# A change to a kernel

A Trainium2 kernel in Tile. Each change is traced through the code before it is run; then its result is given, and at the end why.

## The inputs

From the reference program:

~~~python
D_MODEL = 1024
BATCH = 1
SEQ = 1024
DEPTH = 1
DEC_BATCH = 8
DEC_SEQ = 8
PAST_LEN = 4096
PAGE_SIZE = 128
HEAD_DIM = 64
ATTN_W = D_MODEL // 2
CONV_W = D_MODEL // 4
POOL_W = D_MODEL - ATTN_W - CONV_W
MIX_W = ATTN_W + CONV_W + POOL_W
N_Q_HEADS = ATTN_W // HEAD_DIM
N_KV_HEADS = 2
Q_PER_KV = N_Q_HEADS // N_KV_HEADS
KV_W = N_KV_HEADS * HEAD_DIM
N_BRANCH = 3
CONV_HEADS = CONV_W // HEAD_DIM
CONV_K = 3
CONV_BUF = CONV_K - 1
POOL_WINDOWS = (2, 4, 8, 16)
POOL_GROUPS = len(POOL_WINDOWS)
POOL_GW = POOL_W // POOL_GROUPS
POOL_BUF = max(POOL_WINDOWS) - 1
CMP_BLOCK = 32
CMP_STRIDE = 16
SLC_BLOCK = 64
N_SLC = 16
WINDOW = 512
SLC_QBLOCK = 64
WIN_QBLOCK = 128
FFN_HIDDEN = -(-(8 * D_MODEL) // (3 * 256)) * 256
IN_WIDTHS = (ATTN_W,) + (KV_W,) * 6 + (N_Q_HEADS * N_BRANCH,) + (CONV_W,) * 3 + (POOL_W,)
IN_W = sum(IN_WIDTHS)
IN_SPLITS = tuple(np.cumsum(IN_WIDTHS)[:-1].tolist())
EPS = 1e-6
NEG = -1e30
FORCE = 1e4
ATTN_SCALE = HEAD_DIM ** -0.5
~~~

The reference program's inputs, by name, type and shape:

~~~text
x_prompt: float32 [1, 1024, 1024]
x_sample: float32 [8, 8, 1024]
cache_nsa_kv: float32 [1, 320, 128, 4, 2, 64]
state_win_kv: float32 [1, 8, 512, 2, 2, 64]
state_conv: float32 [1, 8, 2, 256]
state_pool: float32 [1, 8, 15, 256]
page_table: int32 [8, 32]
c_prompt: float32 [1, 1024]
c_sample: float32 [8, 1024]
norm_mix: float32 [1, 1024]
norm_ffn: float32 [1, 1024]
w_ada: float32 [1, 1024, 6144]
b_ada: float32 [1, 6144]
w_in: float32 [1, 1024, 2328]
w_out: float32 [1, 1024, 1024]
q_norm: float32 [1, 64]
k_norm: float32 [1, 3, 64]
cmp_pe: float32 [1, 2, 32, 64]
cmp_w1: float32 [1, 2, 2048, 64]
cmp_w2: float32 [1, 2, 64, 64]
conv_w: float32 [1, 3, 256]
conv_bias: float32 [1, 256]
pool_w: float32 [1, 4, 64, 64]
pool_scale: float32 [1, 256]
w_up: float32 [1, 1024, 5632]
w_down: float32 [1, 2816, 1024]
~~~

## The kernel

This version passes the check below. Parts that the changes do not touch are left out, as marked.

~~~python
from contextlib import ExitStack
import concourse.bass as bass
import concourse.tile as tile
from concourse import mybir
from concourse._compat import with_exitstack
F32 = mybir.dt.float32
F32R = mybir.dt.float32r
BF16 = mybir.dt.bfloat16
I32 = mybir.dt.int32
AF = mybir.ActivationFunctionType
OP = mybir.AluOpType
AX = mybir.AxisListType
PSUM = bass.MemoryType.PSUM
DRAM = bass.MemoryType.DRAM
P = 128
D = 1024
KT = D // P
SEQ = 1024
NB = 8
NT = 8
NS = NB * NT
T = SEQ + NS
CHUNKS = [(0, 384), (384, 384), (768, 320)]
HID = 2816
NH = HID // P
PAGES = 32
NPOOL = 320
PAST = 4096
NCMP = 255
# ... lines 30 to 35 stand in the diff
    "yT": (P, KT, T),
    "kcvcT": (P, 2, T),
    "kskwT": (P, 2, T),
    "vtok": (9, P, 256),
    "winKV": (NB, P, 4, 256),
    "convP": (P, 2, 2),
    "convS": (P, 2, NB, 2),
    "poolP": (P, 2, 15),
    "poolS": (P, 2, NB, 15),
}
class Kernel:
    def __init__(self, ctx, tc, ins, outs):
        self.ctx, self.tc, self.nc, self.i, self.o = ctx, tc, tc.nc, ins, outs
        self.ps_ctx = None
        self.t = {"pe": 0.0, "act": 0.0, "dve": 0.0, "pool": 0.0, "dma": 0.0}
        self.table = None
        self.tasks = []
    def use(self, eng, cost, ready=0.0, table=None):
        if table is not None and table != self.table:
            self.table = table
            cost += 1.3
        self.t[eng] = max(self.t[eng], ready) + cost
        return self.t[eng]
    def spawn(self, prio, gen):
        self.tasks.append([prio if callable(prio) else lambda: prio, 0.0, gen])
    def run(self, *tasks):
        for prio, gen in tasks:
# ... lines 63 to 72 stand in the diff
                self.tasks.remove(task)
    def hold(self, test):
        n = 0
        while not test():
            n += 1
            assert n < 100000
            yield self.t["pe"] + 0.25
    def ready(self, tag):
        return min(self.free[tag]) if self.free[tag] else self.t["pe"] + 0.25
    def take(self, tag):
        f = self.free[tag]
        f.remove(min(f))
        return self.bank(tag)
    def give(self, tag, t):
        self.free[tag].append(t)
    def bank_of(self, tag):
        while not self.free[tag] or min(self.free[tag]) > self.t["pe"]:
            yield self.ready(tag)
        return self.take(tag)
    def mm(self, out, lhsT, rhs, start, stop):
# ... lines 93 to 110 left out
    def evac(self, out, in_, n, ready=None):
        r = self.t["pe"] if ready is None else ready
# ... lines 113 to 117 left out
    def split(self, hi, lo, src, n, ready=0.0, eng=None):
        self.nc.scalar.activation(hi, src, AF.Copy)
        r = self.use("act", 0.09 + n * 0.00084, ready)
        (eng or self.nc.vector).tensor_tensor(lo, src, hi.bitcast(F32), op=OP.subtract)
# ... lines 122 to 131 left out
    def pool(self, name, side="right", **kw):
        return self.tc.tile_pool(name=name, bufs=1, side=side, reuse_waits="tile", **kw)
    def constants(self):
        nc, i = self.nc, self.i
        c = self.ctx.enter_context(self.pool("const", "left"))
        self.c = c
        self.dram = self.ctx.enter_context(self.tc.tile_pool(name="dram", bufs=1, space=DRAM))
# ... lines 139 to 142 left out
        self.pt = c.tile([1, NB * PAGES], I32, name="pt")
# ... lines 144 to 265 left out
    def ada_rounds(self, pool, rs, bufs, eng, tag, margin=0.0):
# ... lines 267 to 270 left out
        def load(i):
            if i < len(steps):
# ... lines 273 to 275 left out
                for g in range(4):
                    t = pool.tile([P, KT // 2, P], F32, name="wada", bufs=bufs)
                    eng.dma_start(t, self.i["wada"][r * 4 + g, :, kh * 4:kh * 4 + 4, hf * P:(hf + 1) * P])
                    W[i].append(t)
                W[i].append(self.use("dma", 2.9, self.t["pe"]) + 2.5)
# ... lines 281 to 315 left out
    def square_sum(self, pool, ss, x, k, n, ready):
# ... lines 317 to 319 left out
        r = self.use("act", 0.09 + n * 0.00084, ready, table="silu")
# ... lines 321 to 324 left out
    def modulate(self, pool, x, c0, n, s, sh, hi, lo, ss, at, tag="b"):
# ... lines 326 to 335 left out
        for k in range(KT):
# ... lines 337 to 339 left out
            if np_ < n:
                v = t[:, np_:n].rearrange("p (b t) -> p b t", t=NT)
                nc.vector.tensor_tensor(v, v, s[:, k, 1:9][:, :, None].to_broadcast([P, NB, NT]), op=OP.mult)
                nc.vector.tensor_tensor(v, v, sh[:, k, 1:9][:, :, None].to_broadcast([P, NB, NT]), op=OP.add)
# ... lines 344 to 346 left out
            at[k] = self.split(hi[:, k, :n], lo[:, k, :n], t[:, :n], n, r)
            if k % 2:
                yield self.t["dve"] - 1.0
    def norm_load(self, pool, c):
# ... lines 351 to 353 left out
        return x, self.use("dma", n * 4096 / 363e3, self.t["pe"]) + 2.0
# ... lines 355 to 360 left out
    def compress_setup(self, pool):
        nc = self.nc
        self.w1 = self.stream_tile()
        w1 = self.w1.rearrange("p a (b m) -> p (a b) m", m=P)
        self.w1 = w1
        nc.sync.dma_start(w1, self.i["w1"].rearrange("p v k m -> p (v k) m"))
        for x in range(2):
            self.compress_load(x)
        yield self.use("dma", 2.9, self.t["pe"]) + 2.5
        acc = yield from self.bank_of("b")
        for kv in range(2):
            for k in range(KT):
                self.mm(acc[:, 2 * kv:2 * kv + 2], w1[:, kv * KT + k, :], self.pe[:, kv, k, :], k == 0, k == KT - 1)
        pa = pool.tile([P, 4], F32, name="pe_a")
        nc.vector.tensor_copy(pa, acc[:, 0:4])
        self.give("b", self.use("dve", 0.1, self.t["pe"]))
        self.pec = self.c.tile([P, 1], F32, name="pec")
        pv = pool.tile([P, 1], F32, name="pe_v")
        nc.vector.tensor_copy(pv[0:64], pa[64:128, 1:2])
        nc.vector.tensor_copy(pv[64:128], pa[0:64, 3:4])
        nc.vector.tensor_tensor(self.pec[0:64], pa[0:64, 0:1], pv[0:64], op=OP.add)
        nc.vector.tensor_tensor(self.pec[64:128], pa[64:128, 2:3], pv[64:128], op=OP.add)
# ... lines 383 to 390 stand in the diff
        for eng, et, a, m in ((nc.sync, E.SP, 0, n - share), (nc.gpsimd, E.Pool, n - share, share)):
            if m:
                _, regs = nc.values_load_multi_w_load_instructions(
                    self.pt[0:1, b * PAGES + p0 + a:b * PAGES + p0 + a + m], engines=[et], min_val=0,
# ... lines 395 to 402 stand in the diff
            self.raw[i] = (t, self.gather(t, "cacheA", i // 4, i % 4 * 8, 8, 3))
    def compress(self, pool, batches, ahead):
        nc = self.nc
        last = batches[-1] * 4 + 3 + ahead
        yield from self.hold(lambda: self.ada_loaded >= 8)
# ... lines 408 to 413 stand in the diff
            for half in range(2):
                uv = (yield from self.bank_of("S")).rearrange("p (v n) -> p v n", v=2)
                for q in range(2):
                    i = b * 4 + half * 2 + q
                    self.compress_load(i)
                    t, at = self.raw[i]
                    yield at
                    rv = t.rearrange("p n (v k c) -> p v k n c", v=2, k=KT)
                    for kv in range(2):
                        for k in range(KT):
                            self.mm(uv[:, kv, q * 128:(q + 1) * 128], self.w1[:, kv * KT + k, :], rv[:, kv, k],
                                    k == 0, k == KT - 1)
                    del self.raw[i]
                    if i + 2 <= last:
                        self.compress_load(i + 2)
                src = uv.rearrange("p v (n g c) -> p v g n c", g=2, c=8)
                dst = slice(half * 16, half * 16 + 16)
                for g in range(2):
                    vg = vt.rearrange("p g (n c) -> p g n c", c=8)[:, g, dst]
                    nc.scalar.activation(vg[0:64], src[64:128, 0, g], AF.Copy)
                    nc.scalar.activation(vg[64:128], src[0:64, 1, g], AF.Copy)
                    pg = pre.rearrange("p g (n c) -> p g n c", c=8)[:, g, dst]
                    nc.vector.tensor_copy(pg[0:64], src[0:64, 0, g])
                    nc.vector.tensor_copy(pg[64:128], src[64:128, 1, g])
                r = max(self.use("act", 0.7, self.t["pe"]), self.use("dve", 0.8, self.t["pe"]))
                self.give("S", r)
            self.spawn(0, self.compress_post(pool, b, vt, pre, r))
    def compress_post(self, pool, b, vt, pre, r):
        nc = self.nc
        nc.vector.tensor_tensor(pre[:, :, 0:255], pre[:, :, 0:255], vt[:, :, 1:256], op=OP.add)
        r = self.use("dve", 0.7, r)
        nc.scalar.activation(vt, pre, AF.Silu, bias=self.pec[:, 0:1])
        yield self.use("act", 0.7, r, table="silu") + 0.2
        o = []
        for t in self.cmp_tags:
            o.append((yield from self.bank_of(t)))
        for kv in range(2):
# ... lines 451 to 456 stand in the diff
        nc.vector.tensor_copy(vc, o[1][:, 0:256])
        self.use("dve", 0.35, self.t["pe"])
        ko = pool.tile([P, 256], F32, name="ko")
        nc.scalar.activation(ko, o[0][:, 0:256], AF.Copy)
        r = self.use("act", 0.55, self.t["pe"])
        for t in self.cmp_tags:
            self.give(t, r)
        yield r + 0.2
        m = yield from self.bank_of(self.cmp_tags[0])
        self.mm(m[:, 0:256], self.mean_h, sq, True, True)
        for h in range(2):
            self.tr(m[:, 256 + h * P:256 + (h + 1) * P], vc[:, h * P:(h + 1) * P])
        kv = pool.tile([P, 2, 256], F32, name="kvo")
        nc.vector.tensor_copy(kv[:, :, P:2 * P], m[:, 256:512].rearrange("p (h d) -> p h d", h=2))
        self.use("dve", 0.35, self.t["pe"])
        nc.scalar.activation(sq, m[:, 0:256], AF.Sqrt, bias=self.eps[:, 0:1])
        r = self.use("act", 0.4, self.t["pe"], table="sqrt")
        self.give(self.cmp_tags[0], r)
        nc.vector.reciprocal(sq, sq)
        nc.vector.scalar_tensor_tensor(kv[:, :, 0:P], ko.rearrange("p (h c) -> p h c", h=2),
# ... lines 477 to 480 left out
        self.cmp_done = b + 1
    def weights(self, pool, srcs, bufs=2, raw_bufs=2, lo_eng=None):
        nc = self.nc
        st = {"l": 0, "s": 0, "g": 0, "raw": {}, "hl": {}}
        def load():
            i = st["l"]
            if i < len(srcs):
                t = pool.tile([P, D], F32, name="w_raw", bufs=raw_bufs)
                nc.sync.dma_start(t, srcs[i])
                st["raw"][i] = (t, self.use("dma", 1.45, self.t["pe"]) + 2.0)
                st["l"] += 1
        def split():
            i = st["s"]
            if i < len(srcs):
                if i >= st["l"]:
                    load()
                t, at = st["raw"].pop(i)
                hi = pool.tile([P, D], F32R, name="w_hi", bufs=bufs)
                lo = pool.tile([P, D], F32R, name="w_lo", bufs=bufs)
                r = self.split(hi, lo, t, D, at, lo_eng)
                v = lambda a: a.rearrange("p (k m) -> p k m", m=P)
                st["hl"][i] = (v(hi), v(lo), r)
                st["s"] += 1
        def get():
            i = st["g"]
            if i >= st["s"]:
                split()
            st["g"] += 1
            return st["hl"].pop(i)
        return load, split, get
    def project(self, w, h, ch, n):
        acc = self.bank()
        for k in range(KT):
            self.mm3(acc[:, :n], (w[0][:, k], w[1][:, k]), (h[ch][0][:, k, :n], h[ch][1][:, k, :n]),
                     k == 0, k == KT - 1)
        return acc[:, :n]
    def token_part(self, pool, h):
        nc = self.nc
        hi = pool.tile([P, KT, 280], F32R, name="wt_hi")
# ... lines 520 to 526 stand in the diff
            c0 = j * P if j < 8 else T - P
            ch = next(k for k, (a, n) in enumerate(CHUNKS) if a <= c0 and c0 + P <= a + n)
            yield from self.hold(lambda: self.h_done > ch)
            yield max(self.h_at[ch])
            s = slice(c0 - CHUNKS[ch][0], c0 - CHUNKS[ch][0] + P)
            acc = self.bank()
            for k in range(KT):
                self.mm3(acc[:, :280], (h[ch][0][:, k, s], h[ch][1][:, k, s]), (hi[:, k], lo[:, k]),
                         k == 0, k == KT - 1)
            self.evac(self.vt[:, j, 0:256], acc[:, 0:256], 256)
            nc.vector.tensor_copy(self.gates[:, j, :], acc[:, 256:280])
            self.use("dve", 0.1)
            nc.gpsimd.dma_start(self.o["vtok"][j], self.vt[:, j, 0:256])
            yield 0.0
        nc.scalar.activation(self.gates, self.gates, AF.Sigmoid)
        self.use("act", 0.4, table="sigmoid")
    def head_norm(self, pool, out, acc, n, gain, tag="b", done=None):
        nc = self.nc
        sq = pool.tile([P, 384], F32, name="h_sq", bufs=2)
        nc.scalar.activation(sq[:, :n], acc, AF.Square)
# ... lines 547 to 559 left out
    def conv_steps(self, pool, j):
        nc = self.nc
        u = pool.tile([P, 2 + SEQ], F32, name="u")
        us = pool.tile([P, NB, 2 + NT], F32, name="us")
# ... lines 564 to 573 left out
        def ch_(ch, acc):
# ... lines 575 to 579 left out
            if np_ < n:
                nc.vector.tensor_tensor(us[:, :, 2:], r(acc, np_, n), r(cgs[ch], np_, n), op=OP.mult)
                parts.append((r(y, np_, n), lambda k: us[:, :, k:k + NT]))
# ... lines 583 to 596 left out
    def pooling_steps(self, pool, j):
# ... lines 598 to 604 left out
        E = L + NB * 23
# ... lines 606 to 609 left out
        def step(ch, acc):
# ... lines 611 to 616 left out
            if ch == 2:
                self.spawn(0, finish(r))
        def finish(r):
# ... lines 620 to 623 left out
            def double(dst, src, sh, rows):
                nc.vector.tensor_tensor(dst[rows, sh:], src[rows, sh:], src[rows, :E - sh], op=OP.add)
                nc.vector.tensor_copy(dst[rows, :sh], src[rows, :sh])
# ... lines 627 to 645 left out
            for c0, n in CHUNKS:
                m = self.bank()
                np_ = min(n, SEQ - c0)
                self.mm(m[:, :np_], pw, e[:, 15 + c0:15 + c0 + np_], True, True)
                if np_ < n:
                    self.mm(m[:, np_:n], pw, es[:, :, 15:], True, True)
                y = pool.tile([P, 384], F32, name="py")
                nc.scalar.activation(y[:, :n], m[:, :n], AF.Copy, scale=self.poolsc[:, j:j + 1])
                self.use("act", 0.22 + n * 0.001, self.t["pe"])
                nc.gpsimd.dma_start(self.mix_d[:, 6 + j, c0:c0 + n], y[:, :n])
            self.pooled += 1
        return step
    def input_projection(self, h):
        nc = self.nc
        yield from self.hold(lambda: self.ada_done)
        zp_ = self.pool("zout", "left")
        zp = zp_.__enter__()
        self.vt = zp.tile([P, 9, 256], F32, name="vt_")
        self.gates = zp.tile([P, 9, 24], F32, name="gates")
        self.q = zp.tile([P, 4, T], F32, name="q")
# ... lines 666 to 672 stand in the diff
            load, split, get = self.weights(z, [self.i["win"][ORDER.index(n)] for n in order], raw_bufs=2, bufs=2)
            def tiles(names, step):
                for nm in names:
                    w = get()
                    load()
                    for ch, (c0, n) in enumerate(CHUNKS):
                        yield max(w[2], max(self.h_at[ch]))
                        acc = self.project(w, h, ch, n)
                        step(nm, ch, acc, c0, n)
                        if ch == 0:
                            split()
            def kcv(nm, ch, acc, c0, n):
                self.evac(self.kcv[:, nm == "vc", c0:c0 + n], acc, n)
            def qk(nm, ch, acc, c0, n):
                if nm[0] == "q":
                    out, gain, done = self.q[:, int(nm[1]), c0:c0 + n], self.qgain[:, 0:1], None
                else:
                    j = int(nm == "kw")
                    out, gain = self.ksw[:, j, c0:c0 + n], self.kgain[:, 1 + j:2 + j]
                    done = lambda: nc.gpsimd.dma_start(self.o["kskwT"][:, j, c0:c0 + n], out)
                self.spawn(0, self.head_norm(hn, out, acc, n, gain, done=done))
            load()
            load()
            split()
            self.spawn(0.5, self.late_ada())
            yield from tiles(["kc", "vc"], kcv)
            nc.gpsimd.dma_start(self.o["kcvcT"], self.kcv)
            with self.pool("conv") as cv:
                for j in range(2):
                    st = dict(zip(("cg", "ch", "bg"), self.conv_steps(cv, j)))
                    yield from tiles([n + str(j) for n in ("cg", "ch", "bg")],
# ... lines 704 to 713 stand in the diff
        yield from self.ada_rounds(self.ada_pool, range(2, 6), 4, self.nc.sync, "b", 3.0)
    def compress_prompt(self, pool, ap):
        nc = self.nc
        w1 = pool.tile([P, 2, 32, 64], F32, name="w1g")
        for kv in range(2):
            for g in range(2):
                s = slice(64 * g, 64 * g + 64)
                nc.sync.dma_start(w1[s, kv], self.i["w1p"][kv])
        w2b = []
        for kv in range(2):
            t = pool.tile([P, P], F32, name="w2b", bufs=2)
            nc.gpsimd.memset(t, 0.0)
            for g in range(2):
                s = slice(64 * g, 64 * g + 64)
                nc.sync.dma_start(t[s, s], self.i["w2"][64 * kv:64 * kv + 64])
            w2b.append(t)
        db = pool.tile([P, 2, 64], F32, name="db")
        for kv in range(2):
            s = slice(64 * kv, 64 * kv + 64)
            for g in range(2):
# ... lines 734 to 737 left out
        r = self.use("dma", 7.0, self.t["pe"]) + 2.5
# ... lines 739 to 744 left out
        for t in ("a", "t"):
            acc.append((yield from self.bank_of(t)))
# ... lines 747 to 756 left out
        for kv in range(2):
# ... lines 758 to 766 left out
        at = pool.tile([P, P], F32, name="pat")
        nc.vector.tensor_copy(at, tr[:, :P])
# ... lines 769 to 772 left out
        self.mm(o[:, 0:64], w2b[0], at[:, 0:64], True, True)
        o2 = yield from self.bank_of("t")
        self.mm(o2[0:64, 0:P], at[:, 64:128], w2b[1], True, True)
# ... lines 776 to 781 left out
    def key_stacks(self, a, n, srcs):
        nc = self.nc
        for j in range(2):
            for g in range(2):
# ... lines 786 to 788 left out
                src = srcs[j][s]
                nc.scalar.activation(kh[s, a:a + n], src, AF.Copy)
                r = self.use("act", 0.09 + n * 0.00084)
                nc.scalar.activation(kh[d, a:a + n], src, AF.Copy)
                self.use("act", 0.09 + n * 0.00084)
                nc.vector.tensor_tensor(kl[s, a:a + n], src, kh[s, a:a + n].bitcast(F32), op=OP.subtract)
# ... lines 795 to 797 left out
    def prompt_attention(self, pool):
        units = [(j, half, br) for j in range(8) for half in range(2) for br in ("slc", "win")]
        self.acc = None
        yield self.stacks_at
        for u, (j, half, br) in enumerate(units):
            if half == 0 and br == "slc":
                self.query_stack(pool, j)
            yield from self.hold(lambda: self.v_done >= u - 1)
            yield from self.scores(pool, u, j, half, br)
    def query_stack(self, pool, j):
        nc = self.nc
        qs = pool.tile([P, 2, 4, P], F32R, name="qs", bufs=2)
        for g in range(2):
            s = slice(64 * g, 64 * g + 64)
            d = slice(64 - 64 * g, 128 - 64 * g)
            src = self.q[s, :, j * P:(j + 1) * P]
            nc.scalar.activation(qs[s, g], src, AF.Copy)
            nc.vector.tensor_tensor(qs[d, g], src, qs[s, g].bitcast(F32), op=OP.subtract)
# ... lines 816 to 818 left out
    def scores(self, pool, u, j, half, br):
# ... lines 820 to 836 left out
        for a, b in zip(cut, cut[1:]):
            ka = max(a, 64)
            parts = [(0, ka - off, ka - a, b - ka, mask[:, m0 + ka:m0 + b])]
            if a == 0:
                parts.append((1, 0, 0, nc_, zc))
            banks.append(([(a, 0, b - a)], parts))
        if br == "win" and j == 7:
            n = cut[-1] - cut[-2]
            banks[-1][0].append((0, n, 64))
            banks[-1][1].append((1, nw, n, nc_, zc))
        Pt = pool.tile([P, 4, SEQ], F32, name="P", bufs=2)
        ready = 0.0
        for h in range(4):
            g, r = h // 2, 2 * half + h % 2
            kh, kl = self.K[kj, g]
            st = pool.tile([P, 2, 4], F32, name="st", bufs=8)
            for x, (pieces, parts) in enumerate(banks):
                S = yield from self.bank_of("S")
                for (a, p0, n) in pieces:
                    self.mm(S[:, p0:p0 + n], qs[:, g, r], kh[:, a:a + n], True, False)
                    self.mm(S[:, p0:p0 + n], qs[:, g, r], kl[:, a:a + n], False, True)
                t = self.t["pe"] + 0.1
                for (y, col, p0, n, mk) in parts:
                    z = x if y == 0 else 0
                    nc.vector.tensor_tensor_reduce(out=Pt[:, h, col:col + n], in0=S[:, p0:p0 + n], in1=mk, scale=-1.0,
                                                   scalar=3e38, op0=OP.add, op1=OP.min, accum_out=st[:, y, z:z + 1])
                    t = self.use("dve", 0.07 + n * 0.00105, t)
                self.give("S", t)
            if len(banks) == 2:
                nc.vector.tensor_tensor(st[:, 0, 0:1], st[:, 0, 0:1], st[:, 0, 1:2], op=OP.min)
                t = self.use("dve", 0.07)
            for y, (b, col, n) in enumerate(seg):
                Ps, sy = Pt[:, h, col:col + n], st[:, y]
# ... lines 870 to 878 left out
                ready = self.use("pool", 0.24 + n * 0.00084, td + 0.1)
            yield 0.0
        self.spawn(0, self.values(pool, u, j, half, br, Pt, seg, ready + 0.1))
    def values(self, pool, u, j, half, br, Pt, seg, ready):
        nc = self.nc
        w0 = max(0, j - 4)
        tiles = []
        for (b, col, n) in seg:
            if b == 0:
                tiles.append((col, n, [self.vcp[0:n, 64 * g:64 * g + 64] for g in range(2)]))
            else:
                for t in range(n // P):
                    kt = t + (w0 if b == 2 else 0)
                    vo = 0 if b == 1 else P
                    tiles.append((col + t * P, P, [self.vt[:, kt, vo + 64 * g:vo + 64 * g + 64] for g in range(2)]))
        yield ready
        yield from self.hold(lambda: self.v_done == u)
# ... lines 896 to 899 left out
        def pv():
            x, n, v, pt, _ = q.pop(0)
            for g in range(2):
                self.mm(A[64 * g:64 * g + 64, 0:256], v[g], pt[:n, 256 * g:256 * g + 256],
                        br == "slc" and x == 0, br == "win" and x == len(tiles) - 1)
        for x, (col, n, v) in enumerate(tiles):
# ... lines 906 to 909 left out
            at = self.evac(pt[:n], tr[:n], 512)
            self.give("t", at)
            q.append((x, n, v, pt, at))
# ... lines 913 to 922 left out
    def sample_setup(self, pool):
        nc = self.nc
        self.qb = pool.tile([P, NB, 64], F32, name="qb")
# ... lines 926 to 936 left out
    def sample_select(self, pool, p, st):
# ... lines 938 to 941 left out
        st.update(part=part, nm=nm, den=den)
        kv = []
        yield from self.hold(lambda: self.cmp_done >= 2 * p + 2)
        for b2 in range(2):
            t = pool.tile([P, 2, 256], F32, name="kvc", bufs=2)
            nc.sync.dma_start(t, self.cmp_d[2 * p + b2])
            kv.append(t)
        yield self.use("dma", 1.5, self.t["pe"]) + 2.5
# ... lines 950 to 994 left out
        st["bias"] = bias
        gr = pool.tile([P, 3], F32, name="gr", bufs=2)
        nc.vector.tensor_reduce(gr, ga, axis=AX.X, op=OP.add)
        st["gr"] = gr
        st["at"] = self.use("dve", 1.3, self.t["pe"]) + 0.2
        self.give("a", st["at"] - 0.8)
# ... lines 1001 to 1003 left out
        for j in range(2):
            self.tr(tr[0:64, 256 + j * P:256 + (j + 1) * P], sn[:, j])
        ct = pool.tile([P, 4, P], F32, name="ct")
        nc.scalar.activation(ct[:, 0:2], tr[:, 0:256].rearrange("p (h c) -> p h c", h=2), AF.Copy)
        nc.scalar.activation(ct[64:128, 2:4], tr[0:64, 256:512].rearrange("p (h c) -> p h c", h=2), AF.Copy)
        r = self.use("act", 0.6, self.t["pe"])
        self.give("t", r)
        yield r + 0.2
        o = yield from self.bank_of("a")
        for b2 in range(2):
            r = self.rows(b2)
            for h in range(2):
                n = P if h == 0 else NCMP - P
                self.mm(o[r, 0:P], ct[:n, h, r], kv[b2][:n, h, P:2 * P], h == 0, h == 1)
        nc.scalar.activation(part[:, 11], o[:, 0:P], AF.Copy)
        self.give("a", self.use("act", 0.2, self.t["pe"]))
        o = yield from self.bank_of("t")
        for j in range(2):
            for b2 in range(2):
                r = self.rows(b2)
# ... lines 1024 to 1034 stand in the diff
        else:
            self.nc.sync.dma_start(kv.rearrange("p (b t) f -> p b t f", b=2),
                                   self.i["swinKV"][2 * p:2 * p + 2].rearrange("b p t f -> p b t f"))
            at = self.use("dma", 2.9, self.t["pe"]) + 2.5
# ... lines 1039 to 1046 stand in the diff
            p, x = divmod(u, 9)
            st = sts[p]
            if x == 0 and p < 3:
# ... lines 1050 to 1057 stand in the diff
                self.mm(S[self.rows(b2), 0:512], self.qb[:, 2 * p + b2], kv[:, b2, :, 0:P], True, True)
            e = pool.tile([P, 512], F32, name="e", bufs=2)
            nx = x if x < 8 else 9
            v = lambda a: a.rearrange("p (j k) -> p j k", k=64)
            if x < 8:
                i1 = st["bias"][:, 8 * x:8 * x + 8][:, :, None].to_broadcast([P, 8, 64])
                nc.vector.tensor_tensor_reduce(out=v(e), in0=v(S[:, 0:512]), in1=i1, scale=-1.0, scalar=3e38,
                                               op0=OP.add, op1=OP.min, accum_out=st["nm"][:, nx:nx + 1])
            else:
                nc.vector.tensor_tensor_reduce(out=e, in0=S[:, 0:512], in1=self.m_win, scale=-1.0, scalar=3e38,
                                               op0=OP.add, op1=OP.min, accum_out=st["nm"][:, nx:nx + 1])
            t = self.use("dve", 0.63, self.t["pe"] + 0.1)
            self.give("S", t)
# ... lines 1071 to 1079 stand in the diff
            self.tr(tr[:, t * P:(t + 1) * P], e[:, t * P:(t + 1) * P])
        pt = pool.tile([P, 512], F32, name="spt", bufs=2)
        r = self.evac(pt, tr, 512)
        self.give("t", r)
        yield r
        o = yield from self.bank_of("a")
        for t in range(4):
            for b2 in range(2):
# ... lines 1088 to 1094 stand in the diff
            yield from self.sample_combine(pool, st, u // 9)
    def sample_combine(self, pool, st, p):
        nc = self.nc
        nm, den, part, gr = st["nm"], st["den"], st["part"], st["gr"]
        w = pool.tile([P, 12], F32, name="cw", bufs=2)
        ds_ = pool.tile([P, 4], F32, name="cs", bufs=2)
        dd = pool.tile([P, 12], F32, name="cd", bufs=2)
        br = ((0, 9), (9, 11))
        for x, (a, b) in enumerate(br):
            nc.vector.tensor_reduce(ds_[:, x:x + 1], nm[:, a:b], axis=AX.X, op=OP.min)
        for x, (a, b) in enumerate(br):
            nc.scalar.activation(w[:, a:b], nm[:, a:b], AF.Exp, scale=-1.0, bias=ds_[:, x:x + 1])
        nc.vector.tensor_tensor(dd[:, 0:11], w[:, 0:11], den[:, 0:11], op=OP.mult)
        for x, (a, b) in enumerate(br):
            nc.vector.tensor_reduce(ds_[:, 2 + x:3 + x], dd[:, a:b], axis=AX.X, op=OP.add)
        nc.vector.reciprocal(ds_[:, 2:4], ds_[:, 2:4])
        nc.vector.tensor_tensor(ds_[:, 2:4], ds_[:, 2:4], gr[:, 1:3], op=OP.mult)
        for x, (a, b) in enumerate(br):
            nc.vector.tensor_scalar(w[:, a:b], w[:, a:b], ds_[:, 2 + x:3 + x], None, op0=OP.mult)
        o = pool.tile([P, P], F32, name="co", bufs=2)
# ... lines 1115 to 1130 left out
    def attention(self, ap, kp_, opened):
# ... lines 1132 to 1136 left out
        pp = opened.enter_context(self.pool("prompt"))
        self.spawn(lambda: 2 + self.v_done / 32, self.prompt_attention(pp))
    def sample(self, opened, cp, batches):
        share = lambda: 1.9 if self.cmp_done < 2 * self.combined + 4 else 3.5
        self.spawn(share, self.compress(cp, batches, 0))
        sp = opened.enter_context(self.pool("samp", "left"))
        yield self.t["dve"]
        self.spawn(lambda: 2 + self.u_done / 36, self.sample_attention(sp))
    def residual(self, out, acc, m, c0, n, gate, x, pool):
# ... lines 1146 to 1148 left out
        if np_ < n:
            r = lambda a: a[:, np_:n].rearrange("p (b t) -> p b t", t=NT)
            tmp = pool.tile([P, NB, NT], F32, name="r_t", bufs=2)
            nc.vector.tensor_tensor(tmp, r(acc), gate[:, m, 1:9][:, :, None].to_broadcast([P, NB, NT]), op=OP.mult)
            nc.vector.tensor_tensor(r(out), r(x), tmp, op=OP.add)
        return self.use("dve", 0.13 + np_ * 0.00104 + (0.27 if np_ < n else 0), self.t["pe"] + 0.1)
    def output_projection(self, wp, pool, nt, x1, h2):
# ... lines 1156 to 1162 left out
        def fetch(ch):
# ... lines 1164 to 1167 left out
            mx[ch] = (t, self.use("dma", n * 8192 / 363e3, self.t["pe"]) + 2.5)
        def parts(ch):
            n = CHUNKS[ch][1]
            t, at = mx.pop(ch)
            res = []
            for k in range(KT):
                hi = pool.tile([P, 384], F32R, name="mh", bufs=10)
                lo = pool.tile([P, 384], F32R, name="ml", bufs=10)
                r = self.split(hi[:, :n], lo[:, :n], t[:, k, :n], n, at)
                res.append((hi[:, :n], lo[:, :n], r))
# ... lines 1178 to 1180 left out
        for ch, (c0, n) in enumerate(CHUNKS):
# ... lines 1182 to 1198 left out
            self.spawn(0, self.late_norm(nt, ch, x1, h2, ss, r))
    def late_norm(self, pool, ch, x1, h2, ss, ready):
        c0, n = CHUNKS[ch]
        yield ready
        yield from self.modulate(pool, x1[ch][:, :, :n], c0, n, self.s2, self.mod[:, 3], h2[ch][0], h2[ch][1], ss, self.h2_at[ch])
        self.n2_done += 1
    def ffn(self, wp, pool, x1, h2):
# ... lines 1206 to 1223 left out
        def down_load(t):
            raw = wp.tile([P, D], F32, name="w_raw", bufs=3)
            nc.sync.dma_start(raw, self.i["wdown"][t])
            hi = pool.tile([P, D], F32R, name="d_hi", bufs=2)
            lo = pool.tile([P, D], F32R, name="d_lo", bufs=2)
            self.split(hi, lo, raw, D, self.use("dma", 1.45, self.t["pe"]) + 2)
# ... lines 1230 to 1251 left out
        for t in range(0, NH + 2, 2):
# ... lines 1253 to 1265 left out
            if w:
# ... lines 1267 to 1270 left out
                if t == 0:
                    yield from self.hold(lambda: self.n2_done >= 3)
# ... lines 1273 to 1285 left out
    def front(self, h):
        with self.pool("norm") as np_:
            with self.pool("ada") as ap:
# ... lines 1289 to 1294 left out
                while self.ada_loaded < 8:
# ... lines 1296 to 1310 left out
    def tail(self, wp, x1, h2, opened):
        with self.pool("nt") as nt:
            with self.pool("out", "left") as op:
                yield from self.output_projection(wp, op, nt, x1, h2)
            fp = opened.enter_context(self.pool("ffn", "left"))
            self.spawn(1, self.ffn(wp, fp, x1, h2))
            yield from self.hold(lambda: self.n2_done >= 3)
    def build(self):
# ... lines 1319 to 1324 left out
        self.combined = 0
        self.n2_done = 0
        self.psum_phase("ps_a", {"S": 2, "b": 6})
        self.cmp_tags = ("b", "b")
        self.raw = {}
        self.cmp_done = self.heads = self.h_done = self.v_done = self.u_done = 0
        self.ada_done = False
        self.ada_loaded = 0
        self.constants()
        st_ = self.pool("stream", "left")
        self.stream = st_.__enter__()
        cp_ = self.pool("cmp", "left")
        cp = cp_.__enter__()
        kp_ = self.pool("kv")
        kp = kp_.__enter__()
        self.ksw = kp.tile([P, 2, T], F32, name="ksw")
        self.kcv = kp.tile([P, 2, T], F32, name="kcv")
        hp_ = self.pool("h")
        hp = hp_.__enter__()
        h = [(hp.tile([P, KT, n], F32R, name=f"h_hi{c}"), hp.tile([P, KT, n], F32R, name=f"h_lo{c}"))
# ... lines 1345 to 1350 stand in the diff
        self.run((1, self.front(h)), (1, self.input_projection(h)), (2, self.compress(cp, range(first), 2)))
        hp_.__exit__(None, None, None)
        self.psum_phase("ps_s", {"S": 4, "t": 2, "a": 2})
        self.cmp_tags = ("t", "a")
        with self.pool("att", "left") as ap:
            self.vcp = ap.tile([64, P], F32, name="vcp")
            self.K = {(j, g): (ap.tile([P, 64 + SEQ], F32R, name=f"kh{j}{g}"), ap.tile([P, 64 + SEQ], F32R, name=f"kl{j}{g}"))
                      for j in range(2) for g in range(2)}
            with ExitStack() as opened:
                self.run((0, self.attention(ap, kp_, opened)), (3, self.sample(opened, cp, range(first, NB))))
        self.zout.__exit__(None, None, None)
        cp_.__exit__(None, None, None)
        st_.__exit__(None, None, None)
        self.psum_phase("ps_f", {"b": 8})
        rp = self.ctx.enter_context(self.pool("res"))
        x1 = [rp.tile([P, KT, n], F32, name=f"x1_{c}") for c, (_, n) in enumerate(CHUNKS)]
        h2 = [(rp.tile([P, KT, n], F32R, name=f"h2h{c}"), rp.tile([P, KT, n], F32R, name=f"h2l{c}"))
              for c, (_, n) in enumerate(CHUNKS)]
        wp = self.ctx.enter_context(self.pool("wts", "left"))
        with ExitStack() as opened:
            self.run((1, self.tail(wp, x1, h2, opened)))
        nc.sync.dma_start(self.o["winKV"], self.i["swinKV"])
# ... lines 1373 to 1378 stand in the diff
    c = np.ascontiguousarray
    f = {k: np.asarray(v) for k, v in inp.items()}
    def feat(a):
        return c(np.moveaxis(a.reshape((KT, P) + a.shape[1:]), 1, 0))
    d = {}
    x = np.concatenate([f["x_prompt"][0], f["x_sample"].reshape(NS, D)], 0)
    d["xT"] = feat(x.T)
    cc = np.concatenate([f["c_prompt"], f["c_sample"], np.zeros((23, D), np.float32)], 0)
    d["cT"] = feat(cc.T)
    d["wada"] = c(f["w_ada"][0].reshape(KT, P, 24, 256).transpose(2, 1, 0, 3))
    d["bada"] = c(f["b_ada"][0].reshape(6, KT, P).transpose(2, 0, 1))
    d["norm1"] = feat(f["norm_mix"][0])
    d["norm2"] = feat(f["norm_ffn"][0])
    d["qgain"] = c(np.tile(f["q_norm"][0], 2)[:, None])
    d["kgain"] = c(np.tile(f["k_norm"][0], (1, 2)).T)
    w = f["w_in"][0]
    hq = [w[:, 64 * k:64 * k + 64] for k in range(8)]
    tiles = [np.concatenate([hq[r], hq[4 + r]], 1) for r in range(4)]
    kc, vc, ks, vs, kw, vw = [w[:, 512 + P * k:512 + P * k + P] for k in range(6)]
    gates = w[:, 1280:1304]
    bg, cg, ch, pi = [w[:, 1304 + 256 * k:1560 + 256 * k] for k in range(4)]
    tiles += [ks, kw, kc, vc]
    for j in range(2):
        s = slice(P * j, P * j + P)
        tiles += [cg[:, s], ch[:, s], bg[:, s]]
    tiles += [pi[:, :P], pi[:, P:]]
    d["win"] = c(np.stack([feat(t).reshape(P, D) for t in tiles]))
    d["wtok"] = feat(np.concatenate([vs, vw, gates], 1))
# ... lines 1407 to 1416 left out
    for kv in range(2):
        order = (0, 1) if kv == 0 else (1, 0)
        u.append(np.concatenate([w1[kv, o].transpose(1, 2, 0, 3).reshape(P, 8, 64) for o in order], -1))
        pl.append(np.stack([pe[kv, o].transpose(1, 2, 0).reshape(P, 8) for o in (0, 1)], -1))
# ... lines 1421 to 1429 left out
    raw = pool[:, :, 0:2].reshape(NPOOL, 8, 8, 2, 2, 2, 64)
    raw = raw.transpose(0, 3, 6, 4, 2, 5, 1).reshape(NPOOL, P, 256)
    d["cacheA"] = c(raw)
# ... lines 1433 to 1436 left out
    kT = sw[:, :, 0].reshape(NB, 4, P, P).transpose(0, 3, 1, 2)
    vv = sw[:, :, 1].reshape(NB, 4, P, P).transpose(0, 2, 1, 3)
    d["swinKV"] = c(np.concatenate([kT, vv], 3))
    d["sconvT"] = c(f["state_conv"][0].reshape(NB, 2, 2, P).transpose(3, 2, 0, 1))
    d["spoolT"] = c(f["state_pool"][0].reshape(NB, 15, 2, P).transpose(3, 2, 0, 1))
    d["ptab"] = c(f["page_table"].reshape(1, NB * PAGES))
    return d
def unlayout(r):
# ... lines 1445 to 1450 left out
    kv = np.stack([kcvc[:, 0], kcvc[:, 1], kskw[:, 0], vt[:, :P]], 1).reshape(T, 4, 2, 64)
# ... lines 1452 to 1454 left out
    old = old.reshape(NB, 512, 2, 2, 64)[:, NT:]
    ws = np.concatenate([old, win[SEQ:].reshape(NB, NT, 2, 2, 64)], 1)
    conv_s = r["convS"].transpose(2, 3, 1, 0).reshape(NB, 2, 256)
    pool_s = r["poolS"].transpose(2, 3, 1, 0).reshape(NB, 15, 256)
    return (
        c(y[:SEQ][None]),
        c(y[SEQ:].reshape(NB, NT, D)),
        c(kv[:SEQ][None, None]),
        c(kv[SEQ:].reshape(NB, NT, 4, 2, 64)[None]),
# ... lines 1464 to 1486 left out
~~~

## The check

Each version is built for the chip and then run in the instruction-level simulator with its race detector on. The run must end, and the outputs must be finite and agree with the reference within bounds. A version can fail by a data race, a semaphore race, a deadlock, NaN or inf, wrong values, a read of memory that it has not written, or a refusal by the build. The simulator fills memory that was never written with NaN and refuses most reads of bytes that still belong to an earlier tile. Tile gives a tile its slot at its first write; tiles of one tag take their slots in the order in which the code first writes them, while other ready work may be reordered; a deadlock over slots is found when the kernel is built.

## Change 1, to the kernel above

~~~diff
--- before.py
+++ after.py
@@ -30,6 +30,7 @@
 NCMPP = 63
 NEG = -1e30
 FORCE = 1e4
+MARGIN = 0.5
 EPS = 1e-6
 ORDER = ["q0", "q1", "q2", "q3", "ks", "kw", "kc", "vc", "cg0", "ch0", "bg0", "cg1", "ch1", "bg1", "p0", "p1"]
 OUT_SHAPES = {
@@ -63,10 +64,10 @@
             self.spawn(prio, gen)
         while self.tasks:
             now = self.t["pe"]
-            task = min((x for x in self.tasks if x[1] <= now), key=lambda x: x[0](), default=None)
+            task = min((x for x in self.tasks if x[1] + MARGIN <= now), key=lambda x: x[0](), default=None)
             if task is None:
                 task = min(self.tasks, key=lambda x: x[1])
-                self.t["pe"] = task[1]
+                self.t["pe"] = max(now, task[1])
             try:
                 task[1] = next(task[2]) or 0.0
             except StopIteration:
@@ -383,8 +384,6 @@
         self.cmp_d = self.dram.tile([NB, P, 2, 256], F32, name="cmp_d")
     def stream_tile(self):
         return self.stream.tile([P, 8, 256], F32, name="stream", bufs=3)
-    def unit_tile(self):
-        return self.units.tile([P, 8, 256], F32, name="unit", bufs=2)
     def gather(self, dst, name, b, p0, n, share=0):
         nc = self.nc
         E = mybir.EngineType
@@ -395,8 +394,8 @@
                     max_val=NPOOL - 1, skip_runtime_bounds_check_because="page tables hold page numbers of the pool")
                 for j in range(m):
                     eng.dma_start(dst[:, a + j, :], self.i[name][bass.ds(regs[j], 1)].rearrange("n p f -> (n p) f"))
-        self.use("pool", share * 1.04, self.t["pe"])
-        return self.use("dma", (n - share) * 0.56, self.t["pe"]) + 2.5
+        r = self.use("pool", share * 1.04, self.t["pe"])
+        return max(r, self.use("dma", (n - share) * 0.56, self.t["pe"])) + 2.5
     def compress_load(self, i):
         if i < NB * 4 and i not in self.raw:
             t = self.stream_tile()
@@ -408,6 +407,8 @@
         if self.w1 is None:
             yield from self.compress_setup(pool)
         for b in batches:
+            yield from self.hold(lambda: self.post_free)
+            self.post_free = False
             vt = pool.tile([P, 2, 256], F32, name="vt")
             pre = pool.tile([P, 2, 256], F32, name="pre")
             nc.vector.memset(pre[:, :, 255:256], 0.0)
@@ -451,6 +452,7 @@
             s = slice(64 * kv, 64 * kv + 64)
             for g in range(2):
                 self.mm(o[kv][64 * g:64 * g + 64, 0:256], self.w2[s, :], vt[s, g, :], True, True)
+        self.post_free = True
         sq = pool.tile([P, 256], F32, name="ksq")
         nc.scalar.activation(sq, o[0][:, 0:256], AF.Square)
         vc = pool.tile([P, 256], F32, name="vcT")
@@ -520,7 +522,7 @@
         lo = pool.tile([P, KT, 280], F32R, name="wt_lo")
         for k in range(KT):
             raw = pool.tile([P, 280], F32, name="wt_raw", bufs=3)
-            nc.gpsimd.dma_start(raw, self.i["wtok"][:, k])
+            nc.scalar.dma_start(raw, self.i["wtok"][:, k])
             r = self.split(hi[:, k], lo[:, k], raw, 280, self.use("dma", 0.45, self.t["pe"]) + 2)
         yield r
         for j in range(9):
@@ -666,7 +668,7 @@
         self.zout = zp_
         with self.pool("tok", "left") as tp:
             yield from self.token_part(tp, h)
-        order = ["kc", "vc", "cg0", "ch0", "bg0", "cg1", "ch1", "bg1", "p0", "p1", "ks", "kw", "q0", "q1", "q2", "q3"]
+        order = ["kc", "vc", "cg0", "ch0", "bg0", "cg1", "ch1", "bg1", "p0", "ks", "kw", "p1", "q0", "q1", "q2", "q3"]
         self.ada2 = self.pool("ada2", "left")
         self.ada_pool = self.ada2.__enter__()
         with self.pool("z", "left") as z, self.pool("hn") as hn:
@@ -704,10 +706,11 @@
                                      lambda nm, ch, acc, c0, n: st[nm[:2]](ch, acc))
             with self.pool("pooling") as pl:
                 self.pooled = 0
-                for j in range(2):
+                for j, names in ((0, ["ks", "kw"]), (1, ["q0", "q1", "q2", "q3"])):
                     step = self.pooling_steps(pl, j)
                     yield from tiles(["p" + str(j)], lambda nm, ch, acc, c0, n: step(ch, acc))
-                yield from tiles(["ks", "kw", "q0", "q1", "q2", "q3"], qk)
+                    yield from tiles(names, qk)
+                    yield from self.hold(lambda: self.pooled > j)
                 yield from self.hold(lambda: self.pooled == 2 and self.heads == 18 and 5 in self.ada_at)
         self.ada2.__exit__(None, None, None)
     def late_ada(self):
@@ -1024,11 +1027,17 @@
                 self.mm(o[r, j * P:(j + 1) * P], ct[64:128, 2 + j, r], self.vt[64:128, 8, j * P:(j + 1) * P], True, True)
         nc.vector.tensor_copy(part[:, 8:11:2], o[:, 0:256].rearrange("p (h c) -> p h c", h=2))
         self.give("t", self.use("dve", 0.35, self.t["pe"]))
-    def sample_load(self, u):
-        if u >= 36:
-            return None
+    def sample_load(self, pool):
+        if self.cmp_done == NB and self.stream_left:
+            self.unit_free += ["stream"] * 3
+            self.stream_left = False
+        while self.unit_free and self.unit_next < 36:
+            src = self.unit_free.pop(0)
+            t = self.stream_tile() if src == "stream" else pool.tile([P, 8, 256], F32, name="unit", bufs=2)
+            self.loads[self.unit_next] = self.sample_fetch(self.unit_next, t) + (src,)
+            self.unit_next += 1
+    def sample_fetch(self, u, kv):
         p, x = divmod(u, 9)
-        kv = self.unit_tile()
         if x < 8:
             for b2 in range(2):
                 at = self.gather(kv[:, 4 * b2:4 * b2 + 4], "cacheB", 2 * p + b2, 4 * x, 4)
@@ -1039,8 +1048,11 @@
         return kv.rearrange("p (b t) f -> p b t f", b=2), at
     def sample_attention(self, pool):
         nc = self.nc
-        self.units = pool
-        loads = {u: self.sample_load(u) for u in range(2)}
+        self.loads = {}
+        self.unit_free = ["unit"] * 2
+        self.stream_left = True
+        self.unit_next = 0
+        self.sample_load(pool)
         sts = [{} for _ in range(4)]
         self.spawn(1, self.sample_select(pool, 0, sts[0]))
         for u in range(36):
@@ -1050,8 +1062,8 @@
                 if p > 0:
                     yield from self.hold(lambda: self.combined >= p)
                 self.spawn(1, self.sample_select(pool, p + 1, sts[p + 1]))
-            yield from self.hold(lambda: "at" in st and u in loads)
-            kv, at = loads.pop(u)
+            yield from self.hold(lambda: "at" in st and u in self.loads and self.u_done >= u - 1)
+            kv, at, src = self.loads.pop(u)
             yield max(at, st["at"])
             S = yield from self.bank_of("S")
             for b2 in range(2):
@@ -1071,9 +1083,9 @@
             nc.scalar.activation(e, e, AF.Exp, scale=-1.0, bias=st["nm"][:, nx:nx + 1],
                                  accum_out=st["den"][:, nx:nx + 1])
             t = self.use("act", 0.36, t + 0.1, table="exp")
-            self.spawn(2, self.sample_values(pool, u, st, kv, e, nx, t + 0.2, loads))
+            self.spawn(2, self.sample_values(pool, u, st, kv, e, nx, t + 0.2, src))
             yield 0.0
-    def sample_values(self, pool, u, st, kv, e, nx, ready, loads):
+    def sample_values(self, pool, u, st, kv, e, nx, ready, src):
         yield ready
         tr = yield from self.bank_of("t")
         for t in range(4):
@@ -1088,7 +1100,8 @@
                 self.mm(o[self.rows(b2), 0:P], pt[:, t * P + 64 * b2:t * P + 64 * b2 + 64], kv[:, b2, t, P:2 * P],
                         t == 0, t == 3)
         self.give("a", self.evac(st["part"][:, nx], o[:, 0:P], P))
-        loads[u + 2] = self.sample_load(u + 2)
+        self.unit_free.append(src)
+        self.sample_load(pool)
         self.u_done += 1
         if u % 9 == 8:
             yield from self.hold(lambda: self.u_done >= u + 1)
@@ -1345,6 +1358,7 @@
              for c, (_, n) in enumerate(CHUNKS)]
         self.mix_d = self.dram.tile([P, 8, T], F32, name="mix_d")
         self.w1 = None
+        self.post_free = True
         self.constants2()
         self.pool_counts()
         first = 2
@@ -1373,6 +1387,7 @@
         self.ps_ctx.__exit__(None, None, None)
 @with_exitstack
 def decoder_step(ctx: ExitStack, tc: tile.TileContext, ins, outs):
+    ctx.enter_context(tc.manual_schedule())
     Kernel(ctx, tc, ins, outs).build()
 def layout(inp):
     import numpy as np
~~~

### Trace

1. Hunks in order.
 - `MARGIN = 0.5`, and `run` needs `x[1] + MARGIN <= now`; the fallback sets `max(now, task[1])`. Emission order changes.
 - `unit_tile` is removed; `gather` returns a different time estimate.
 - `post_free` gates the `vt` and `pre` tiles (one slot each).
 - `wt_raw` DMAs (three slots) move from gpsimd to scalar.
 - The weight order becomes p0, ks, kw, p1, q0 to q3, with a hold on `self.pooled > j`.
 - `sample_load(pool)` and `sample_fetch` feed units from two "unit" slots, and later three "stream" slots.
 - `loads` becomes `self.loads`, with `src` passed along and a new hold on `u_done`.
 - `post_free = True` is set at build, and `tc.manual_schedule()` is entered.

2. `run`. Can the loop spin? At the start pe is 0, so 0 + 0.5 <= 0 is false and the fallback runs the task with the smallest time. A `hold` yields pe + 0.25, so at the next fallback pe rises to that time. A task with time between now - 0.5 and now is reached by the fallback, and `max(now, ...)` keeps the clock from moving back. `bank_of` tests `min(free) > pe`, which is false once its own time is reached. Progress is kept.

3. `manual_schedule`. The name suggests that each engine takes its instructions in code order. Data waits then point backwards in the code. What can close a cycle is a slot: a tile whose first write stands in the code before the last reads of the tile it replaces. Each tag touched is therefore tested by emission order. On leaving, the stack closes the later pools first and this context last.

4. `post_free`. Batch 0: True at build, set False, `vt` and `pre` made, `compress_post` spawned. The post's last read of `pre` is the Silu activation; its last reads of `vt` are the four `self.mm(o[kv]...)`. The flag is raised on the line after them, so batch 1's memset of `pre` is emitted after every read of the old tiles. Could the hold never end? The post has priority 0 and needs two banks, while `compress` holds before taking "S", so it blocks no bank. Phase two starts with True because `run` ends only when every task has. Under code order this gate is what prevents a cycle.

5. `ksq`, `vcT`, `ko` and `kvo` have one slot each and are written after the flag. Can post b+1 write them before post b has read them? Batch b+1 must first emit 4 x 16 matmuls of 128 columns over several yields, while post b stays at priority 0 with one bank to get. The overlap would need a very long bank wait, and nothing printed suggests one.

6. `wt_raw` on scalar. k = 3 reuses the slot of k = 0, whose readers are the activation and the subtract of split 0. Both are emitted earlier; the subtract is on VectorE and depends only on that activation. The ACT queue waits at the DMA, then goes on. A DMA from ACT is HWDGE, and no cast is asked for (F32 to F32), so it is legal.

7. Weight order. The calls consume p0; ks, kw; p1; q0 to q3, matching `order` entry by entry, so `get()` returns the right tile. Slots: load 0, load 1, split 0; then get 0, load 2 (raw 0 already split), split 1 after chunk 0; get 1, load 3, split 2 into w_hi slot 0, whose projections of tile 0 are all emitted. The last trip loads nothing, as `i < len(srcs)` fails.

8. Pooling. `pooling_steps(pl, 1)` reuses one-slot tiles while `finish` of j = 0 may still be pending. The added hold on `pooled > j` closes that before j advances; the lambda's late-bound `j` is read only inside its own trip. The final hold, `pooled == 2 and heads == 18`, still precedes the pool's exit.

9. `head_norm` tasks now run beside `finish`. `h_sq` has two slots, and a new task appears only after one chunk's projection of 24 products. Whether "b" banks could run out depends on `bank` and `head_norm`, whose lines are left out.

10. Sample loads. Start: `unit_free` holds two, so units 0 and 1 load. Values 0 emits its last read of `kv` and then appends "unit", so unit 2's write follows those reads. When `cmp_done == NB`, three "stream" entries are added once. Do three slots exist? `w1` holds one and at most two raw tiles the others; `cmp_done` is set at the end of each post, and the last post follows every `w1` matmul and every raw read. So three are free. Shape [P, 8, 256] matches both tags. The stream pool is left only after attention. Unit 35 is the last: `unit_next < 36` stops the loop.

11. `e` and `spt` have two slots. Earlier, unit u waited for `loads[u]`, set by values u-2. Now loads run up to five ahead, so that wait is gone; `self.u_done >= u - 1` replaces it. At u = 2 it needs one finished unit, at u = 35 it needs 34. Could the count be met by u-1 while u-2 is pending? Values tasks have equal priority, `min` takes the earlier in the list, and the older is ready first. An inversion is conceivable at a yield but unlikely. `sample_combine` runs after `u_done` is raised, and `sample_select` keeps its hold on `combined`.

12. Other tags under code order: `P` has two slots, and `v_done >= u - 1` puts values u-2 before scores u; `qs` is rewritten two queries later, after its scores. `mh` and `ml` (ten slots for eight per chunk) and `wada` depend on lines left out.

13. Weighing. Values and shapes are unchanged, and each new reuse has a line in front of it. The riskiest access is the write of `e` and of stream tiles with units five ahead, closed by the `u_done >= u - 1` hold and by `cmp_done == NB`. The remaining risk is a slot cycle under the fixed order in unprinted parts, which would be a deadlock. The forecast is a pass.

Verdict before the run: it passes the check (chance of passing: 69 in 100).

### Result

The version passed the check.

## Why change 1 passed

A near version deadlocked:

~~~text
DeadlockException: Deadlock detected!
Tile pre_753 (needed by I-754, InstMemset from kernel.py::412) is waiting for a slot of tag 'pre' (without tag= or offset=, a tile's tag is its name) of pool 'cmp' (bufs=1); all of that tag's slots are held by pre_550.
Tile stream_901 (needed by I-925, InstDMACopy from kernel.py::396) is waiting for a slot of tag 'stream' (without tag= or offset=, a tile's tag is its name) of pool 'stream' (bufs=3); all of that tag's slots are held by stream_313, stream_774, stream_827.
If the tiles on a line above must be live at the same time, raise bufs= for their tag or give some of them another tag.
  line 1493, in kernel: with _tile.TileContext(nc) as tc:
~~~

From that version to this one:

~~~diff
--- before.py
+++ after.py
@@ -408,4 +408,6 @@
             yield from self.compress_setup(pool)
         for b in batches:
+            yield from self.hold(lambda: self.post_free)
+            self.post_free = False
             vt = pool.tile([P, 2, 256], F32, name="vt")
             pre = pool.tile([P, 2, 256], F32, name="pre")
@@ -451,4 +453,5 @@
             for g in range(2):
                 self.mm(o[kv][64 * g:64 * g + 64, 0:256], self.w2[s, :], vt[s, g, :], True, True)
+        self.post_free = True
         sq = pool.tile([P, 256], F32, name="ksq")
         nc.scalar.activation(sq, o[0][:, 0:256], AF.Square)
@@ -666,5 +669,5 @@
         with self.pool("tok", "left") as tp:
             yield from self.token_part(tp, h)
-        order = ["kc", "vc", "cg0", "ch0", "bg0", "cg1", "ch1", "bg1", "p0", "p1", "ks", "kw", "q0", "q1", "q2", "q3"]
+        order = ["kc", "vc", "cg0", "ch0", "bg0", "cg1", "ch1", "bg1", "p0", "ks", "kw", "p1", "q0", "q1", "q2", "q3"]
         self.ada2 = self.pool("ada2", "left")
         self.ada_pool = self.ada2.__enter__()
@@ -704,8 +707,9 @@
             with self.pool("pooling") as pl:
                 self.pooled = 0
-                for j in range(2):
+                for j, names in ((0, ["ks", "kw"]), (1, ["q0", "q1", "q2", "q3"])):
                     step = self.pooling_steps(pl, j)
                     yield from tiles(["p" + str(j)], lambda nm, ch, acc, c0, n: step(ch, acc))
-                yield from tiles(["ks", "kw", "q0", "q1", "q2", "q3"], qk)
+                    yield from tiles(names, qk)
+                    yield from self.hold(lambda: self.pooled > j)
                 yield from self.hold(lambda: self.pooled == 2 and self.heads == 18 and 5 in self.ada_at)
         self.ada2.__exit__(None, None, None)
@@ -1355,4 +1359,5 @@
         self.mix_d = self.dram.tile([P, 8, T], F32, name="mix_d")
         self.w1 = None
+        self.post_free = True
         self.constants2()
         self.pool_counts()
~~~

The place most likely to break was `pre` and `vt`, one slot each. `self.spawn(0, self.compress_post(...))` only appends a task. Without the gate, `compress` runs straight on to the next batch and emits `nc.vector.memset(pre[:, :, 255:256], 0.0)` before the post has emitted its first instruction. The old tile's readers, the add into `pre` and the Silu, then stand behind that memset. The add is on VectorE too, so if code order is kept, the memset waits for a slot whose reader is queued after it.

That is the near version's message: `pre_753`, needed by the InstMemset, waits on `pre_550`. `stream_901` is likely downstream: its three slots are `stream_313` (likely `w1`) and two raw tiles whose matmuls cannot get on.

Here `hold(lambda: self.post_free)` stops the next batch until the post has emitted the add, the Silu and the four `self.w2` matmuls, the last reads of `pre` and `vt`. The first value is `self.post_free = True` in `build`.

That `manual_schedule` keeps code order is inferred from its name and the message. Before the change that line was absent and ready work could be reordered, which likely protected the same memset. The pooling hunks differ too, but the message names no tile of theirs; their need is not run.

On a chip. No chip run of this version is shown, and a pass in the simulator leaves that open.

The trace in hindsight. The forecast was right, and step 4 decided it: it named the gate, the last readers and the cycle. It did not note that `spawn` is followed by no yield, so that without the gate the memset comes first at every batch change inside one `compress` call.

Step 3 guessed code order from a name; the near version's deadlock supports it. Steps 8, 9 and 12 rest partly on left-out lines. Step 11 left open whether values u-1 could overtake u-2, since `u_done >= u - 1` is only a count. Step 13 ranked `e` and the stream tiles as riskiest, while the run shows `pre`; those accesses are closed as the trace said.

To carry over. When a kernel written as interleaved generators is put under a manual schedule, check for each one-slot tile that the next first write is emitted after the old tile's last reader. Spawning the reader's task emits nothing until the spawner yields.
